# A change to a kernel

A Trainium2 kernel in raw Bass. Each change is traced through the code before it is run; then its result is given, and at the end why.

## The inputs

From the reference program:

~~~python
D_MODEL = 1024
BATCH = 1
SEQ = 512
DEPTH = 2
N_MIXERS = 2
N_MLA_LAYERS = (DEPTH + 1) // 2
N_DIFF_LAYERS = DEPTH // 2
MLA_NOPE = 128
MLA_ROPE = 64
MLA_V = 128
MLA_HEADS = D_MODEL // MLA_V
MLA_Q_LORA = 384
MLA_KV_LORA = 256
MLA_ROPE_THETA = 10000.0
DIFF_HEAD_DIM = 64
DIFF_HEADS = D_MODEL // (2 * DIFF_HEAD_DIM)
DIFF_ROT_DIM = DIFF_HEAD_DIM // 4
ROPE_THETA = 500000.0
D_FF = 4 * D_MODEL
Q_BLOCK = 128
DEEPNORM_ALPHA = (2 * DEPTH) ** 0.25
DEEPNORM_BETA = (8 * DEPTH) ** -0.25
LN_EPS = 1e-5
RMS_EPS = 1e-6
CHUNK = 64
FOX_HEADS = 8
FOX_HEAD_DIM = D_MODEL // FOX_HEADS
RET_HEADS = 4
RET_QK_DIM = D_MODEL // RET_HEADS
RET_V_DIM = 2 * D_MODEL // RET_HEADS
D_FF_2 = -(-8 * D_MODEL // (3 * 256)) * 256
ROPE_BASE = 10000.0
EPS = 1e-6
N_FOX_LAYERS = (DEPTH + 1) // 2
N_RET_LAYERS = DEPTH // 2
_drawn_inputs = setup_inputs
def setup_inputs(seed=0):
    out = dict(first_inputs(seed))
    for name, value in second_inputs(seed + 1).items():
        if name != "x":
            out[name + "_2"] = value
    return out
def setup_inputs(seed=0):
    import zlib
    import numpy as np
    out = dict(_drawn_inputs(seed))
    spreads = {}
    factors = {'mla_q_norm': 8.0,
     'mla_kv_norm': 8.0,
     'diff_lambda_q2': 8.0,
     'diff_subln': 5.651,
     'final_norm_2': 23.687,
     'norm_ffn_2': 2.692,
     'norm_mix_2': 2.89}
    for name, (base, spread) in spreads.items():
        noise = np.random.default_rng([zlib.crc32(name.encode()), seed]).standard_normal(out[name].shape)
        drawn = base * np.exp(spread * noise) if base else spread * noise
        out[name] = __import__('jax').numpy.asarray(drawn.astype(out[name].dtype))
    for name, factor in factors.items():
        out[name] = (out[name] * factor).astype(out[name].dtype)
    return out
~~~

## The kernel

This version passes the check below. Parts that the changes do not touch are left out, as marked.

~~~python
import math
from contextlib import ExitStack
import concourse.bass as bass
import numpy as np
from concourse import mybir
F32 = mybir.dt.float32
F32R = mybir.dt.float32r
I32 = mybir.dt.int32
ACT = mybir.ActivationFunctionType
ALU = mybir.AluOpType
AX = mybir.AxisListType.X
P = 128
T = 512
TT = T // P
D = 1024
KC = D // P
PAIRS = 4
NOPE, ROPE, MV = 128, 64, 128
QL, KVL = 384, 256
# ... lines 20 to 27 left out
MLA_SCALE = (NOPE + ROPE) ** -0.5
DIFF_SCALE = 64 ** -0.5
FOX_SCALE = 128 ** -0.5
RET_SCALE = RDK ** -0.5
SLOT = 3 * 384 + 2 * 512
QUARTERS = 4
# ... lines 34 to 50 left out
    for bank, places in DIFF_SCORES if t == "diff" else PLAIN_SCORES:
# ... lines 52 to 68 left out
TAIL_COUNT = {x: n + 1 for n, x in enumerate(TAIL)}
# ... lines 70 to 82 left out
RET_LAST_BANKS = (6, 7, 4, 5, 0, 1, 2, 3)
def output_slot(p):
    return 0 if p == PAIRS - 1 else 5
def values_bank(head):
# ... lines 87 to 93 stand in the diff
        return (2, 3)[j]
    if t == "mla":
        return (6, 7)[j] if p == 0 else 6
    return (5, 6)[j]
# ... lines 98 to 111 left out
def plan():
    units, blocks = [], []
    def unit(name, dmas=1):
        units.append((name, dmas))
    def done(name, *parts):
        blocks.extend((name, x) for x in parts)
    unit("kv"), done("kv", 0, 1)
    unit("pe", 3), done("pe", 0, 1)
# ... lines 120 to 126 stand in the diff
        for which, n in TAIL:
            done(names[which], n)
    def relu_mlp(t):
        for g in range(G1 + 1):
            if g < G1:
                unit(f"{t}.u{g}"), done(f"{t}.u{g}", 0, 1)
            if g:
                unit(f"{t}.d{g - 1}")
# ... lines 135 to 214 left out
def after(names, by=1):
# ... lines 216 to 219 left out
def memory(nc, ctx, dram):
# ... lines 221 to 229 left out
    def upto(name, n):
        return sem(name), n + COUNTED.get(name, (name, 0))[1]
    m.sem, m.upto = sem, upto
    m.bank = [ctx.enter_context(nc.psum_tensor(f"bank{n}", [P, 512], F32)) for n in range(8)]
# ... lines 234 to 238 left out
    m.sq = tok[:, :].rearrange("p (k t) -> p k t", k=KC)
# ... lines 240 to 246 left out
    def view(at, n, a=None):
        w = work[:, at:at + n]
        return w if a is None else w.rearrange("p (a b) -> p a b", a=a)
    m.rows = view(0, P)
    m.q, m.k, m.v = view(0, 1024, 2), view(1024, 1024, 2), view(2048, 1024, TT)
    m.q_pe, m.k_pe = view(3072, 512), view(3584, 512)
    m.probs, m.probs2, m.turned = view(4096, 1280), view(5376, 1280), view(6656, 1280)
# ... lines 254 to 260 stand in the diff
    m.squares, m.centered = view(4096, D), view(4096 + D, 2 * D, 2)
    m.rb_q = view(9472, 512)
    m.pos, m.ang, m.turns = view(9984, 512), view(10496, 512), view(11008, 512)
    m.rb = sb("rstd_rows", [P, T])
    m.rope_cos, m.rope_sin = sb("rope_cos", [P, T]), sb("rope_sin", [P, T])
    m.consts = sb("consts", [P, 6 * P + 4])
    m.ident, m.mask, m.tri = m.consts[:, 0:P], m.consts[:, P:5 * P], m.consts[:, 5 * P:6 * P]
    m.rope_cols = m.consts[:, 6 * P:6 * P + 4]
    m.ones = sb("ones", [P, P])
    m.cols = sb("cols", [P, NROWS])
    m.eps = sb("eps", [P, 3])
    m.std, m.rcol = sb("std", [P, 2 * TT]), sb("rstd_cols", [P, 2 * TT])
# ... lines 273 to 284 left out
    at = ROWS[name][0] + n
    return m.cols[:, at:at + 1]
def weight(m, names, width, kc):
    s = slot(names)
    return tuple(w[:, s, 0:width].rearrange("p (k n) -> p k n", k=kc) for w in (m.w_hi, m.w_lo))
def sp_program(m, sp):
    d, s = m.dram, m.sem
    def raw(names, at, width, kc=None):
        v = m.w_raw[:, slot(names), at:at + width]
        return v.rearrange("p (k n) -> p k n", k=kc) if kc else v
    def load(names, parts, i=None):
        if INDEX[names[0]] >= 2:
            sp.wait_ge(*m.upto("w_lo_ready", along(i, [QUARTERS * (INDEX[n] - 1) for n in names])))
        for dst, src in parts:
            sp.dma_start(dst, src).then_inc(s(f"w_landed{slot(names)}"), 16)
    def cols(w, first, n):
        return w.rearrange("(k p) n -> p k n", p=P)[:, :, bass.ds(first, n)]
    def rows(w, first, n, c0=0, c1=D):
# ... lines 303 to 307 left out
    sp.dma_start(m.consts[:, :], d["c_square"]).then_inc(s("consts_in"), 16)
    wide(["kv"], d["mla_w_dkv"][0], [0])
    for t in range(TT):
        sp.dma_start(m.x[:, t, :], d["x"][0, t * P:(t + 1) * P, :]).then_inc(s(f"x{t}_in"), 16)
# ... lines 312 to 315 left out
    for name, (at, n) in ROWS.items():
        v = d[name]
        v = v.rearrange("l (k p) -> (l k) p", p=P)
        sp.dma_start(m.rows[at:at + n, :], v).then_inc(s("rows_in"), 16)
    sp.dma_start(m.pos.bitcast(I32), d["positions"].broadcast_to([P, T])).then_inc(s("pos_in"), 16)
    wide(["cq"], d["mla_w_dq"][0], [P])
    def layernorm_rows(which, layer):
        sp.dma_start(m.gain, d[f"ln_{which}_g"][layer:layer + 1, :].broadcast_to([P, D])).then_inc(s("ln_rows_in"), 16)
        sp.dma_start(m.shift, d[f"ln_{which}_b"][layer:layer + 1, :].broadcast_to([P, D])).then_inc(s("ln_rows_in"), 16)
    def rms_row(row):
        sp.dma_start(m.gain_2[:, :], row.broadcast_to([P, D])).then_inc(s("gain_in"), 16)
    def mla_pair(p):
        n = [f"mla.p{p}"]
        uq = raw(n, 0, 1152, 3)
        parts = [(uq[:, :, at:at + width], cols(d["mla_w_uq"][0], p * 2 * (NOPE + ROPE) + first, width)) for at, first, width in
                 ((0, 0, NOPE), (NOPE, NOPE + ROPE, NOPE), (2 * NOPE, NOPE, ROPE), (2 * NOPE + ROPE, 2 * NOPE + ROPE, ROPE))]
        load(n, parts + [(raw(n, 1152, 1024, 2), cols(d["mla_w_ukv"][0], p * 512, 512))])
    mla_pair(0)
    for n, x in enumerate(("q1", "k1", "q2", "k2")):
        sp.dma_start(m.lam_in[:, n, :], d[f"diff_lambda_{x}"].broadcast_to([P, 64])).then_inc(s("lam_in"), 16)
    sp.dma_start(m.wf[:, :, :], cols(d["fox_w_in_2"][0], 3 * D, 8)).then_inc(s("wf_in"), 16)
    sp.dma_start(m.b_f[:, :], d["fox_b_f_2"].broadcast_to([P, 8])).then_inc(s("wf_in"), 16)
    rms_row(d["norm_mix_2"][0:1, :])
# ... lines 339 to 345 stand in the diff
    def relu_mlp(t, layer, beside):
        up, down = d["ffn_w_up"][layer], d["ffn_w_down"][layer]
        wide([f"{t}.u0"], up, [0])
# ... lines 349 to 351 left out
        with sp.Fori(0, G1 - 2) as i:
# ... lines 353 to 381 left out
    def beside_ffn0():
        sp.wait_ge(*m.upto("mla_rope_made", 2))
        sp.dma_start(m.pos.bitcast(I32), d["positions"].broadcast_to([P, T])).then_inc(s("pos_in"), 16)
        sp.wait_ge(*m.upto("ln0_done", TT))
        layernorm_rows("ffn", 0)
    def beside_diff():
        sp.wait_ge(*m.upto("ln1_done", TT))
        layernorm_rows("mix", 1)
    def beside_ffn1():
        sp.wait_ge(*m.upto("ln2_done", TT))
# ... lines 392 to 398 left out
    sp.wait_ge(*m.upto("ln3_done", TT))
    sp.dma_start(m.sel[0:64, :, :], d["c_sel"]).then_inc(s("sel_in"), 16)
    sp.wait_ge(*m.upto("fox_normed", TT))
# ... lines 402 to 409 left out
    def beside_sw0():
        sp.wait_ge(*m.upto("sw0_normed", TT))
        rms_row(d["norm_mix_2"][1:2, :])
        sp.dma_start(m.ret_angles, d["c_angles"]).then_inc(s("ret_tables_in"), 16)
    def beside_sw1():
        sp.wait_ge(*m.upto("sw1_normed", TT))
# ... lines 416 to 421 left out
        at = (lambda first, width: along(i, [first + width * h for h in hs]) if i is not None else first + width * hs[0])
# ... lines 423 to 429 left out
    def ret_out(hs, i=None):
        for half in range(2):
            names = [f"ret.o{half}{h}" for h in hs]
            first = i * 4 if i is not None else 4 * hs[0]
# ... lines 434 to 440 left out
    for name, part, first in (("v10", 1, 2 * D), ("g00", 0, 4 * D), ("g10", 1, 4 * D)):
# ... lines 442 to 470 left out
def pe_weights(m, pe, names, i=None, parts=QUARTERS):
    pe.wait_ge(*m.upto("w_lo_ready", along(i, [QUARTERS * INDEX[n] + parts for n in names])))
def pe_features(m, out, w, c0, x, kc):
    mm = m.nc.tensor.matmul
    for k in range(kc):
        hi, lo = w[0][:, k, c0:c0 + P], w[1][:, k, c0:c0 + P]
        mm(out, hi, x[0][:, k, :], start=k == 0, stop=False)
        mm(out, hi, x[1][:, k, :], start=False, stop=False)
        last = mm(out, lo, x[0][:, k, :], start=False, stop=k == kc - 1)
    last.then_inc(m.sem("blocks_done"), 1)
# ... lines 481 to 486 left out
        last = mm(out, lo, w[0][:, k, c0:c0 + n], start=False, stop=k == kc - 1)
# ... lines 488 to 500 left out
                last.then_inc(m.sem("blocks_done"), 1)
# ... lines 502 to 527 left out
def pe_input(m, pe, t, made, source, added, count, unit, turned=False, beside=None):
    for half in range(2):
        if half or not turned:
            pe_input_turn(m, pe, t, made, source, half)
        pe.wait_ge(*m.upto(added, count - 2))
# ... lines 533 to 535 left out
def pe_last_groups(m, pe, t, groups, beside, beside_at):
# ... lines 537 to 539 left out
    for which, n in TAIL:
        at, w = 2 * ((groups - 2 + which) % 2), weight(m, [names[which]], 2048, 2)
# ... lines 542 to 560 left out
        else:
            if (which, n) == (1, 1):
                pe_weights(m, pe, [names[1]])
            last = pe_tokens(m, out, w, x, 2, n // 2, 512, 512 * (n % 2))
        last.then_inc(s("blocks_done"), 1)
def residual_tile(m):
# ... lines 567 to 579 stand in the diff
    h = (m.h_hi, m.h_lo)
    pe.wait_ge(*m.upto("consts_in", 16))
    for t in range(TT):
        pe.wait_ge(*m.upto(f"x{t}_in", 16))
        for k in range(KC):
            last = nc.tensor.transpose(b[k][:, t * P:(t + 1) * P], m.x[:, t, k * P:(k + 1) * P], m.ident)
            if t == TT - 1:
                last.then_inc(s("x_turned"), 1)
    pe_weights(m, pe, ["kv"])
    pe.wait_ge(*m.upto("mla_h_lo", 2))
    pe_first_blocks(m, pe, "mla", [(b[j][:, :], weight(m, ["kv"], 2048, KC), j * P) for j in range(2)])
# ... lines 591 to 607 stand in the diff
    for kbs in ((0,), (1, 3), (2,)):
        for kb in kbs:
            bank, at = TURN_AT[kb]
            for q in range(kb, TT):
                src = m.probs[:, PACKED[q] + kb * P:PACKED[q] + kb * P + P]
                last = nc.tensor.transpose(b[bank][:, at + (q - kb) * P:at + (q - kb) * P + P], src, m.ident)
        last.then_inc(s(f"{t}_turned"), 1)
# ... lines 615 to 628 left out
        last = mm(out[:, kb * P:T], m.v[:, kb, j * P:(j + 1) * P], m.turned[:, TURNED[kb]:TURNED[kb] + w],
                  start=n == 0, stop=n == 3, skip_group_check=True)
    last.then_inc(s(f"{t}_values"), 1)
def pe_scores(m, pe, t, head):
    s, b, mm = m.sem, m.bank, m.nc.tensor.matmul
    p, j = head // 2, head % 2
    first = 2 if head == 0 and t != "mla" else head + 1
    pe.wait_ge(*m.upto(f"{t}_q_in", first))
# ... lines 637 to 644 stand in the diff
    if head:
        pe.wait_ge(*m.upto(f"{t}_turned_in", 3 * head))
    if t == "diff":
        places = {(q, n): (bank, at) for q, n, bank, at, _ in score_tiles("diff")}
        for q, n in DIFF_ISSUE:
            bank, at = places[q, n]
            w, half = (q + 1) * P, slice(64 * n, 64 * n + 64)
            if (q, n) == (1, 1):
                pe.wait_ge(*m.upto("diff_map0", TT * head + 1))
            mm(b[bank][:, at:at + w], m.q[half, j, q * P:(q + 1) * P], m.k[half, j, 0:w], start=True, stop=True)\
                .then_inc(s(f"diff_map{n}"), 1)
        return
    for q in range(TT):
# ... lines 658 to 663 stand in the diff
            last = mm(out, m.q_pe[half, tile], m.k_pe[half, 0:w], start=False, stop=True)
        else:
            last = mm(out, m.sel_r[0:64, head, :], m.c_rows[0:64, 0:w], start=False, stop=True)
        last.then_inc(s(f"{t}_scores"), 1)
def pe_output(m, pe, t, p, ns, heads=(0, 1)):
    s, b, mm = m.sem, m.bank, m.nc.tensor.matmul
    w = weight(m, [f"{t}.o{p}"], 2048, 2)
    banks, at = output_banks(t, p), output_slot(p)
# ... lines 672 to 682 left out
def pe_pairs(m, pe, t, before_q=None):
    s, b, mm = m.sem, m.bank, m.nc.tensor.matmul
    h = (m.h_hi, m.h_lo)
    q_lat, kv_lat = (m.act_hi[:, 2:5, :], m.act_lo[:, 2:5, :]), (m.act_hi[:, 0:2, :], m.act_lo[:, 0:2, :])
    def wait(event, n):
        pe.wait_ge(*m.upto(f"{t}_{event}", n))
    def output_added(p, bank):
        banks = output_banks(t, p)
        wait("acc", KC * p + max(n for n in range(KC) if banks[n % len(banks)] == bank) + 1)
    def unit(x, p):
        return [f"mla.p{p}" if t == "mla" else f"{t}.{x}{p}"]
    def parts(x, p):
        sl = slot(unit(x, p))
        at, n, k = (0, 1152, 3) if x == "q" else (1152, 1024, 2)
        return tuple(w[:, sl, at:at + n].rearrange("p (k n) -> p k n", k=k) for w in (m.w_hi, m.w_lo))
# ... lines 698 to 703 stand in the diff
                output_added(p - 2, 5), output_added(p - 2, 6)
        elif p and t == "mla":
            wait("q_in", 2 * p + 1)
        out = b[query_bank(t, p, j)][:, :]
        if t == "mla":
            pe_features(m, out, parts("q", p), j * NOPE, q_lat, 3)
        else:
            pe_features(m, out, weight(m, unit("q", p), 2048, KC), j * P, h, KC)
    def keys(p, j):
        out = b[key_bank(t, p, j)][:, :]
        if t == "mla":
            if p and j:
                wait("k_in", 2 * p + 1)
            pe_features(m, out, parts("k", p), j * (NOPE + MV), kv_lat, 2)
            return
        if j == 0:
            pe_weights(m, pe, unit("k", p))
        if p:
# ... lines 722 to 731 stand in the diff
        if t == "mla":
            if p and tile == 0:
                wait("k_in", 2 * p + 2)
            elif p and tile == 2:
                wait("pe_scaled", p + 1)
            w = tuple(a.rearrange("p k (j n) -> p k j n", j=2)[:, :, :, NOPE:NOPE + MV] for a in parts("k", p))
# ... lines 738 to 746 left out
        if tile == 0 and p:
            wait("k_in", 2 * p + 1)
        elif tile == 2:
            wait("k_in", 2 * p + 2 if p else 1)
        pe_tokens(m, out, weight(m, unit("v", p), 2048, KC), h, KC, tile).then_inc(s("blocks_done"), 1)
    def head_values(head):
        p = head // 2
        wait("v_in", TT * p + TT)
        if head == 0 and t == "mla":
            wait("k_in", 2)
        elif 0 < head < HEADS - 1:
            wait("o_lo", head)
        if head % 2 == 0 and p in (1, 2):
            output_added(p - 1, 7)
        pe_values(m, pe, t, head, b[values_bank(head)])
    def turn_out(head):
        if t == "diff":
            pe.wait_ge(*m.upto("diff_o_normed", head + 1))
            for q in range(TT):
                last = m.nc.tensor.transpose(b[values_bank(head)][:, q * P:(q + 1) * P], m.tmp[:, 0, q * P:(q + 1) * P], m.ident)
            last.then_inc(s("diff_o_turned"), 1)
    def output(p, ns):
        if 0 in ns:
            pe_weights(m, pe, [f"{t}.o{p}"])
            wait("v_in", TT * min(p + 2, PAIRS))
            wait("o_lo", 2 * p + 2)
# ... lines 773 to 780 stand in the diff
            gates = pe_fox_gates(m, pe) if t == "fox" else [lambda: None] * 3
            before_q()
            gates[0]()
            if t == "fox":
                pe_input_blocks(m, pe, "fox", "fox.k0", 1, (2, 3))
            else:
                keys(0, 0), keys(0, 1)
# ... lines 788 to 790 left out
            gates[2]()
            values(0, 2), values(0, 3)
        pe_scores(m, pe, t, 0)
# ... lines 794 to 804 stand in the diff
            values(p, 2), values(p, 3)
        else:
            queries(p, 0)
            pe_turn(m, pe, t, a)
            queries(p, 1)
            head_values(a)
            pe_scores(m, pe, t, c)
# ... lines 812 to 821 left out
    def attend_last():
# ... lines 823 to 833 left out
        wait("o_lo", 2 * p + 1), wait("acc", KC * p)
# ... lines 835 to 837 left out
        wait("turned_in", 3 * c + 3)
        turn_out(c)
        pe_output(m, pe, t, p, (4, 5, 6), (0,))
        wait("o_lo", 2 * p + 2)
# ... lines 842 to 879 left out
        at = 2 * (gs[0] % 2)
# ... lines 881 to 887 left out
                .then_inc(m.sem("blocks_done"), 1)
# ... lines 889 to 910 left out
        at = 2 * (gs[0] % 2)
# ... lines 912 to 918 left out
                .then_inc(m.sem("blocks_done"), 1)
# ... lines 920 to 936 left out
def pe_retention(m, pe, beside):
    s, b, mm, nc = m.sem, m.bank, m.nc.tensor.matmul, m.nc
    h = (m.h_hi, m.h_lo)
    def step(i, hs, project, attend, write=True):
        first = hs[0] == 0
# ... lines 942 to 1091 left out
def act_split(m, act, names, i=None):
    n0, sl = INDEX[names[0]], slot(names)
    width = SLOT if names[0].startswith("mla.p") else 2048
# ... lines 1095 to 1097 left out
    m.nc.scalar.activation(m.w_hi[:, sl, 0:width], m.w_raw[:, sl, 0:width], ACT.Copy).then_inc(m.sem("w_hi_ready"), 1)
def act_rope(m, act, t, steps):
    s, run = m.sem, m.nc.scalar.activation
# ... lines 1101 to 1103 left out
    run(m.rope_sin[:, :], m.ang, ACT.Sin, scale=m.rope_cols[:, c + 1:c + 2]).then_inc(s(f"{t}_rope_made"), 1)
    run(m.turns, m.ang, ACT.Abs).then_inc(s(f"{t}_rope_abs"), 1)
    act.wait_ge(*m.upto(f"{t}_rope_abs", 1))
    run(m.rope_cos[:, :], m.turns, ACT.Sin, scale=-1.0, bias=m.eps[:, 2:3]).then_inc(s(f"{t}_rope_made"), 1)
def act_start(m, act):
    s, b, run = m.sem, m.bank, m.nc.scalar.activation
    act_split(m, act, ["kv"])
    for k in range(KC):
        act.wait_ge(*m.upto("x_turned", k + 1))
        run(m.h_hi[:, k, :], b[k][:, :], ACT.Copy).then_inc(s("mla_h_hi"), 1)
    act_split(m, act, ["pe"])
    act.wait_ge(*m.upto("cols_turned", 1))
    run(m.cols[:, :], b[7][:, 0:NROWS], ACT.Copy).then_inc(s("cols_in"), 1)
    act_rope(m, act, "mla", ROPE_STEPS)
    act_split(m, act, ["cq"])
    def latent(n, bank, name, part, gain, at):
        act.wait_ge(*m.upto("blocks_done", BLOCK[name, part]))
        if n == 0:
            act.wait_ge(*m.upto("cols_in", 1))
        run(m.act_hi[:, n, :], bank[:, :], ACT.Copy, scale=col(m, gain, at)).then_inc(s("lat_hi"), 1)
        run(m.sq[:, n, :], bank[:, :], ACT.Square).then_inc(s("lat_sq"), 1)
    latent(0, b[0], "kv", 0, "mla_kv_norm", 0)
# ... lines 1126 to 1140 stand in the diff
        m.nc.scalar.activation(m.h_hi[:, 2 * j:2 * j + 2, 256 * half:256 * half + 256],
                               m.bank[4 + j][:, :].rearrange("p (k t) -> p k t", k=2), ACT.Copy).then_inc(m.sem(f"{t}_h_hi"), 1)
def act_std(m, act, t, tile, eps, bias=0.0):
    s, run = m.sem, m.nc.scalar.activation
    run(m.squares, m.x[:, tile, :], ACT.Square, bias=bias, accum_out=m.x_sq[:, tile:tile + 1]).then_inc(s(f"{t}_sq"), 1)
    act.wait_ge(*m.upto(f"{t}_sq", tile + 1))
    run(m.x_std[:, tile:tile + 1], m.x_sq[:, tile:tile + 1], ACT.Sqrt, scale=1 / D, bias=m.eps[:, eps:eps + 1]).then_inc(s(f"{t}_std"), 1)
def act_layernorm(m, act, t, to, first, second):
# ... lines 1149 to 1151 left out
    def scale(tile):
# ... lines 1153 to 1168 left out
def act_rms(m, act, t, added, complete, first, second):
    def scale(tile):
# ... lines 1171 to 1180 left out
def act_pairs(m, act, t):
    s, b, run = m.sem, m.bank, m.nc.scalar.activation
    def exps(head):
        maps = 2 if t == "diff" else 1
        for nth, (q, n, *_) in enumerate(score_tiles(t)):
# ... lines 1186 to 1188 left out
            run(out, out, ACT.Exp, scale=-1.0, bias=m.neg_max[:, row], accum_out=m.row_sum[:, row]).then_inc(s(f"{t}_exps"), 1)
    def turned(head):
        for n, w in enumerate((512, 512, 256)):
            act.wait_ge(*m.upto(f"{t}_turned", 3 * head + n + 1))
            run(m.turned[:, 512 * n:512 * n + w], b[n][:, 0:w], ACT.Copy).then_inc(s(f"{t}_turned_in"), 1)
    def head_out(head):
        act.wait_ge(*m.upto(f"{t}_values", head + 1))
        out = b[values_bank(head)]
        if t == "diff":
# ... lines 1198 to 1204 left out
            for q in range(TT):
                run(m.o_std[:, q:q + 1], m.o_sq[:, q:q + 1], ACT.Sqrt, scale=1 / P, bias=m.o_eps[:, head % 2, q:q + 1]).then_inc(s("diff_o_std"), 1)
        else:
            run(m.act_hi[:, output_slot(head // 2) + head % 2, :], out[:, :], ACT.Copy).then_inc(s(f"{t}_o_hi"), 1)
# ... lines 1209 to 1213 left out
    def values(p, half):
        names = [f"mla.p{p}" if t == "mla" else f"{t}.v{p}"]
        for tile in (2 * half, 2 * half + 1):
# ... lines 1217 to 1219 left out
            scale = m.rcol[:, tile:tile + 1] if t == "mla" else 1.0
            run(m.v[:, tile, :], src, ACT.Copy, scale=scale).then_inc(s(f"{t}_v_in"), 1)
    def split(name):
        act_split(m, act, [name])
# ... lines 1224 to 1229 stand in the diff
                act_fox_gates(m, act, lambda: split("fox.v0"), lambda: split("fox.q1"))
            else:
                split("diff.v0"), split("diff.q1")
# ... lines 1233 to 1278 left out
def act_fox_gates(m, act, split_v, split_q):
    s, b, run = m.sem, m.bank, m.nc.scalar.activation
# ... lines 1281 to 1285 left out
    run(e, e, ACT.Exp, scale=-1.0).then_inc(s("fox_gate_steps"), 1)
# ... lines 1287 to 1289 left out
def act_fox_sums(m, act):
    s, run = m.sem, m.nc.scalar.activation
    act.wait_ge(*m.upto("fox_c_turned", 1))
    act.wait_ge(*m.upto("fox_c_clear", 1))
    run(m.c_rows[0:8, :], m.bank[0][0:8, :], ACT.Copy, scale=-1.0).then_inc(s("fox_c_high"), 1)
    act.wait_ge(*m.upto("sel_in", 16))
    run(m.sel_r[0:64, :, :], m.sel[0:64, :, :], ACT.Copy).then_inc(s("fox_sel"), 1)
def act_relu_mlp(m, act, t):
    s, b, run = m.sem, m.bank, m.nc.scalar.activation
# ... lines 1299 to 1326 left out
    s, b, run = m.sem, m.bank, m.nc.scalar.activation
# ... lines 1328 to 1351 left out
def act_retention(m, act):
    s, b, run = m.sem, m.bank, m.nc.scalar.activation
    def step(i, hs, project, attend, write=True):
# ... lines 1355 to 1370 left out
        if attend:
            for c in range(4):
# ... lines 1373 to 1375 left out
                run(m.act_hi[:, c if project else RET_SLOTS[c], :], b[2 + c][:, :], ACT.Copy).then_inc(s("ret_o_hi"), 1)
# ... lines 1377 to 1403 left out
def act_program(m, act):
# ... lines 1405 to 1410 left out
    run = m.nc.scalar.activation
# ... lines 1412 to 1417 left out
    run(m.wf_hi[:, :, :], m.wf[:, :, :], ACT.Copy).then_inc(s("fox_wf_hi"), 1)
# ... lines 1419 to 1428 left out
def dve_rope(m, dve, t, n_in):
# ... lines 1430 to 1432 left out
    def done(ins):
        ins.then_inc(s(f"{t}_rope_steps"), 1)
        step[0] += 1
        if step[0] < ROPE_STEPS:
            dve.wait_ge(*m.upto(f"{t}_rope_steps", step[0]))
    dve.wait_ge(*m.upto("pos_in", 16 * n_in))
    dve.wait_ge(*m.upto("consts_in", 16))
    done(v.tensor_copy(m.ang, m.pos.bitcast(I32)))
    done(v.tensor_scalar(m.ang, m.ang, m.rope_cols[:, c:c + 1], None, ALU.mult))
    done(v.tensor_scalar(m.turns, m.ang, 1 / (2 * math.pi), ROUND, ALU.mult, ALU.add))
    done(v.tensor_scalar(m.turns, m.turns, -ROUND, None, ALU.add))
# ... lines 1444 to 1455 stand in the diff
        v.tensor_copy(swapped[32 * n:32 * n + 32, :], src[32 * (n ^ 1):32 * (n ^ 1) + 32, :]).then_inc(s(sem_steps), 1)
    v.tensor_tensor(turned, src, m.rope_cos[:, :], ALU.mult).then_inc(s(sem_steps), 1)
    dve.wait_ge(*m.upto(sem_steps, before(4)))
    v.tensor_tensor(swapped, swapped, m.rope_sin[:, :], ALU.mult).then_inc(s(sem_steps), 1)
    dve.wait_ge(*m.upto(sem_steps, before(6)))
    return v.tensor_tensor(out, turned, swapped, ALU.add)
def dve_start(m, dve):
    s, b, v = m.sem, m.bank, m.nc.vector
    v.memset(m.ones[:, :], 1.0).then_inc(s("set_up"), 1)
    for n, value in enumerate((LN_EPS, RMS_EPS, math.pi / 2)):
        v.memset(m.eps[:, n:n + 1], value).then_inc(s("set_up"), 1)
    for k in range(KC):
        dve.wait_ge(*m.upto("mla_h_hi", k + 1))
        v.tensor_tensor(m.h_lo[:, k, :], b[k][:, :], m.h_hi[:, k, :].bitcast(F32), ALU.subtract).then_inc(s("mla_h_lo"), 1)
    dve_rope(m, dve, "mla", 1)
    def latent(n, bank, gain, at):
# ... lines 1472 to 1501 stand in the diff
def dve_add_block(m, dve, t, n, bank, names, part, i, steps, first, sums=False, before=None):
    s, v = m.sem, m.nc.vector
    x = residual_block(m, t, n)
    dve.wait_ge(*m.upto("blocks_done", block_done(i, names, part)))
    if not first:
        dve.wait_ge(*m.upto(f"{t}_acc", before or along(i, [KC * (g - 1) + n + 1 for g in steps])))
# ... lines 1508 to 1510 left out
    elif first and t in POST_NORMED:
        v.scalar_tensor_tensor(out=x, in0=x, scalar=ALPHA, in1=bank[:, :], op0=ALU.mult, op1=ALU.add).then_inc(s(f"{t}_acc"), 1)
    else:
        v.tensor_tensor(x, x, bank[:, :], ALU.add).then_inc(s(f"{t}_acc"), 1)
# ... lines 1515 to 1520 left out
def dve_rms_tile(m, dve, t, tile, out, rows):
    s, v = m.sem, m.nc.vector
    dve.wait_ge(*m.upto(f"{t}_std", tile + 1))
    v.reciprocal(m.x_rstd[:, tile:tile + 1], m.x_std[:, tile:tile + 1]).then_inc(s(f"{t}_rstd"), 1)
    dve.wait_ge(*m.upto(f"{t}_rstd", tile + 1))
    if tile == 0:
        dve.wait_ge(*m.upto("gain_in", 16 * rows))
# ... lines 1528 to 1531 left out
def dve_layernorm(m, dve, add, added, complete, t, rows, to, held):
    s, v = m.sem, m.nc.vector
    def center(tile):
        add(tile)
        dve.wait_ge(*m.upto(added, complete[tile]))
        at = slice(2 * tile, 2 * tile + 1), slice(2 * tile + 1, 2 * tile + 2)
        mean = m.x_neg_mean[:, tile:tile + 1]
        v.tensor_scalar(mean, m.x_sum[:, at[0]], m.x_sum[:, at[1]], -1.0 / D, ALU.add, ALU.mult).then_inc(s(f"{t}_mean"), 1)
        dve.wait_ge(*m.upto(f"{t}_mean", tile + 1))
        if tile == 0:
            dve.wait_ge(*m.upto("ln_rows_in", 32 * rows))
        v.scalar_tensor_tensor(out=m.centered[:, tile % 2, :], in0=m.x[:, tile, :], scalar=mean, in1=m.gain, op0=ALU.add, op1=ALU.mult)\
            .then_inc(s(f"{t}_centered"), 1)
    def finish(tile):
        dve.wait_ge(*m.upto(f"{t}_std", tile + 1))
        v.reciprocal(m.x_rstd[:, tile:tile + 1], m.x_std[:, tile:tile + 1]).then_inc(s(f"{t}_rstd"), 1)
        dve.wait_ge(*m.upto(f"{t}_rstd", tile + 1))
        dve.wait_ge(*m.upto(f"{t}_centered", tile + 1))
        v.scalar_tensor_tensor(out=m.x[:, tile, :], in0=m.centered[:, tile % 2, :], scalar=m.x_rstd[:, tile:tile + 1], in1=m.shift,
                               op0=ALU.mult, op1=ALU.add).then_inc(s(f"{t}_done"), 1)
    def scale(tile):
# ... lines 1553 to 1558 left out
def dve_rms(m, dve, add, t, rows, held):
    def scale(tile):
# ... lines 1561 to 1571 left out
def dve_pairs(m, dve, t, end):
    s, b, v = m.sem, m.bank, m.nc.vector
    maps = 2 if t == "diff" else 1
    def maxima(head):
        for nth, (q, n, bank, at, _) in enumerate(score_tiles(t)):
            w, row = (q + 1) * P, slice(maps * q + n, maps * q + n + 1)
            if t == "diff":
                for a_map in range(2):
                    if DIFF_READY[bank][a_map]:
                        dve.wait_ge(*m.upto(f"diff_map{a_map}", TT * head + DIFF_READY[bank][a_map]))
            else:
                dve.wait_ge(*m.upto(f"{t}_scores", TT * head + q + 1))
            v.tensor_tensor_reduce((m.probs, m.probs2)[n][:, PACKED[q]:PACKED[q] + w], b[bank][:, at:at + w], m.mask[:, T - w:T], -1.0, -MASKED,
                                   ALU.add, ALU.min, m.neg_max[:, row]).then_inc(s(f"{t}_neg_max"), 1)
    def normalize(head, nths=range(TT)):
        for nth in nths:
            q, exps = query_tiles(t)[nth]
            dve.wait_ge(*m.upto(f"{t}_exps", TT * maps * head + exps))
            rec, out = m.row_rec[:, q:q + 1], m.probs[:, PACKED[q]:PACKED[q] + (q + 1) * P]
            v.reciprocal(rec, m.row_sum[:, maps * q + maps - 1:maps * q + maps]).then_inc(s(f"{t}_row_rec"), 1)
            dve.wait_ge(*m.upto(f"{t}_row_rec", TT * head + nth + 1))
            if t == "diff":
                ratio = m.row_rec[:, TT + q:TT + q + 1]
                v.scalar_tensor_tensor(out=ratio, in0=rec, scalar=m.lam[:, 5:6], in1=m.row_sum[:, 2 * q:2 * q + 1], op0=ALU.mult, op1=ALU.mult)\
                    .then_inc(s("diff_ratio"), 1)
                dve.wait_ge(*m.upto("diff_ratio", TT * head + nth + 1))
                v.scalar_tensor_tensor(out=out, in0=m.probs2[:, PACKED[q]:PACKED[q] + (q + 1) * P], scalar=ratio, in1=out, op0=ALU.mult, op1=ALU.add)\
                    .then_inc(s("diff_probs"), 1)
                if nth == TT - 1:
                    first = m.row_sum[:, :].rearrange("p (q n) -> p q n", n=2)[:, :, 0]
                    v.scalar_tensor_tensor(out=m.o_eps[:, head % 2, :], in0=first, scalar=RMS_EPS, in1=first, op0=ALU.mult, op1=ALU.mult)\
                        .then_inc(s("diff_o_eps"), 1)
            else:
                v.tensor_scalar(out, out, rec, None, ALU.mult).then_inc(s(f"{t}_probs"), 1)
    def take(x, p, j):
        name = f"mla.p{p}" if t == "mla" else f"{t}.{x}{p}"
        dve.wait_ge(*m.upto("blocks_done", BLOCK[name, f"{x}{j}" if t == "mla" else j]))
        bank = b[(query_bank if x == "q" else key_bank)(t, p, j)]
        out = m.q if x == "q" else m.k
        if p and j:
            if t == "diff":
                for a_map in range(2):
                    dve.wait_ge(*m.upto(f"diff_map{a_map}", TT * 2 * p))
            else:
                dve.wait_ge(*m.upto(f"{t}_scores", TT * 2 * p))
        n = 2 * p + j
        if t == "diff":
            scale = DIFF_SCALE if x == "q" else 1.0
            swapped, turned = (m.rtmp[:, 2 * (x == "k") + e, :] for e in range(2))
            if n:
                dve.wait_ge(*m.upto(f"diff_{x}_in", n))
            steps = f"diff_{x}_steps"
            v.scalar_tensor_tensor(out=turned, in0=bank[:, :], scalar=scale, in1=m.rope_cos[:, :],
                                   op0=ALU.mult, op1=ALU.mult).then_inc(s(steps), 1)
            v.stream_shuffle(swapped, bank[:, :], ROT_SWAP).then_inc(s(steps), 1)
            dve.wait_ge(*m.upto(steps, 3 * n + 2))
            v.scalar_tensor_tensor(out=swapped, in0=swapped, scalar=scale, in1=m.rope_sin[:, :], op0=ALU.mult, op1=ALU.mult).then_inc(s(steps), 1)
            dve.wait_ge(*m.upto(steps, 3 * n + 3))
            v.tensor_tensor(out[:, j, :], turned, swapped, ALU.add).then_inc(s(f"diff_{x}_in"), 1)
        elif t == "fox":
            v.tensor_scalar(out[:, j, :], bank[:, :], FOX_SCALE if x == "q" else 1.0, None, ALU.mult).then_inc(s(f"fox_{x}_in"), 1)
        else:
            rows = m.rb_q if x == "q" else m.rb[:, :]
            scale = 1.0 if x == "k" else MLA_SCALE
            v.scalar_tensor_tensor(out=out[:, j, :], in0=bank[:, :], scalar=scale, in1=rows, op0=ALU.mult, op1=ALU.mult)\
                .then_inc(s(f"{t}_{x}_in"), 1)
    def take_rotated(p):
        dve.wait_ge(*m.upto("blocks_done", BLOCK[f"mla.p{p}", "pe"]))
        if p:
            dve.wait_ge(*m.upto("mla_pe_in", p))
        v.scalar_tensor_tensor(out=m.tmp[:, 2, :], in0=b[rotated_bank(p)][:, :], scalar=MLA_SCALE, in1=m.rb_q, op0=ALU.mult, op1=ALU.mult)\
            .then_inc(s("mla_pe_scaled"), 1)
        dve.wait_ge(*m.upto("mla_pe_scaled", p + 1))
        dve_rotate(m, dve, m.q_pe, m.tmp[:, 2, :], m.tmp[:, 0, :], m.tmp[:, 1, :], "mla_pe_steps", lambda n: 6 * p + n).then_inc(s("mla_pe_in"), 1)
    def head_norm(head):
        dve.wait_ge(*m.upto("diff_o_std", TT * head + TT))
        v.reciprocal(m.o_rstd[:, :], m.o_std[:, :]).then_inc(s("diff_o_rstd"), 1)
# ... lines 1649 to 1651 left out
        v.tensor_tensor(m.tmp[:, 0, :].rearrange("p (q d) -> p q d", q=TT), b[values_bank(head)][:, :].rearrange("p (q d) -> p q d", q=TT),
                        m.o_rstd[:, :].unsqueeze(2).to_broadcast([P, TT, P]), ALU.mult).then_inc(s("diff_o_normed"), 1)
    def head_low(head):
        dve.wait_ge(*m.upto(f"{t}_o_hi", head + 1))
        at, out = output_slot(head // 2) + head % 2, b[values_bank(head)]
        if t == "diff":
            v.scalar_tensor_tensor(out=m.act_lo[:, at, :], in0=out[:, :], scalar=m.lam[:, 6:7], in1=m.act_hi[:, at, :].bitcast(F32),
                                   op0=ALU.mult, op1=ALU.subtract).then_inc(s("diff_o_lo"), 1)
        else:
            v.tensor_tensor(m.act_lo[:, at, :], out[:, :], m.act_hi[:, at, :].bitcast(F32), ALU.subtract).then_inc(s(f"{t}_o_lo"), 1)
    def added(p, n, sums=False):
        banks = output_banks(t, p)
# ... lines 1664 to 1681 stand in the diff
        else:
            maxima(c), take("q", p, 1), head_norm(a), take("k", p, 0), normalize(c), take("k", p, 1)
            head_low(a), head_norm(c), head_low(c)
        maxima(c + 1)
# ... lines 1686 to 1712 left out
def dve_fox_gates(m, dve, take):
    s, b, v = m.sem, m.bank, m.nc.vector
    v.tensor_scalar(m.c_rows[0:64, :], m.mask[0:64, :], 0.0, None, ALU.mult).then_inc(s("fox_c_clear"), 1)
    take("q", 0, 0), take("q", 0, 1)
    dve.wait_ge(*m.upto("fox_logits", 1))
    for t in range(TT):
        v.tensor_tensor(m.gate_f[:, 0, t, :], b[4][:, 8 * t:8 * t + 8], m.b_f[:, :], ALU.add).then_inc(s("fox_z"), 1)
    z, e, log_f, ln, u, rec = (m.gate_f[:, n, :, :] for n in range(6))
    dve.wait_ge(*m.upto("fox_gate_steps", 2))
    v.tensor_scalar(u, e, 1.0, None, ALU.add).then_inc(s("fox_log1p"), 1)
    dve.wait_ge(*m.upto("fox_log1p", 1))
    v.scalar_tensor_tensor(out=e, in0=u, scalar=-1.0, in1=e, op0=ALU.add, op1=ALU.subtract).then_inc(s("fox_log1p"), 1)
    v.reciprocal(rec, u).then_inc(s("fox_log1p"), 1)
    dve.wait_ge(*m.upto("fox_log1p", 3))
    v.tensor_tensor(e, e, rec, ALU.mult).then_inc(s("fox_log1p"), 1)
# ... lines 1728 to 1730 left out
    v.tensor_tensor(log_f, log_f, e, ALU.add).then_inc(s("fox_log_f"), 1)
# ... lines 1732 to 1736 left out
    v.scalar_tensor_tensor(out=m.c_rows[32:40, :], in0=b[0][0:8, :], scalar=-1.0, in1=m.c_rows[0:8, :].bitcast(F32),
                           op0=ALU.mult, op1=ALU.subtract).then_inc(s("fox_c_low"), 1)
def dve_lambda(m, dve):
    s, v = m.sem, m.nc.vector
    dve.wait_ge(*m.upto("lam_in", 64))
    for n in range(2):
# ... lines 1743 to 1745 left out
        v.tensor_reduce(m.lam[:, n:n + 1], m.lam_in[:, 2 * n, :], AX, ALU.add).then_inc(s("lam_dots"), 1)
    v.tensor_scalar(m.lam[:, 6:7], col(m, "diff_subln", 0), 1.0 - LAMBDA_INIT, None, ALU.mult).then_inc(s("lam_steps"), 1)
# ... lines 1748 to 1750 left out
    v.tensor_scalar(m.lam[:, 5:6], m.lam[:, 4:5], LAMBDA_INIT, -1.0, ALU.add, ALU.mult).then_inc(s("lam_steps"), 1)
    dve.wait_ge(*m.upto("lam_steps", 3))
def dve_last_groups(m, dve, t, groups, sums):
    base = KC * (groups - 2)
    def adder(which):
        def add(n):
            before = base + TAIL_COUNT[0, n] if which else base - KC + n + 1
# ... lines 1758 to 1795 left out
        at = 2 * (gs[0] % 2)
# ... lines 1797 to 1821 left out
def dve_retention(m, dve, end):
    s, b, v = m.sem, m.bank, m.nc.vector
    def step(i, hs, project, attend, write=True):
        def left_before(sem, per, more):
            dve.wait_ge(*m.upto(f"ret_{sem}", along(i, [per * (x - 1) + more for x in hs])))
        def take(x):
            out, scale = (m.q, 1.0) if x == "q" else (m.k, RET_SCALE)
            t = [m.rtmp[:, n, :] for n in range(4)]
            steps = s(f"ret_{x}_steps")
            def before(n):
                dve.wait_ge(steps, along(i, [3 * h + n for h in hs]))
            if x == "k":
                dve.wait_ge(*m.upto("ret_q_roped", along(i, [h + 1 for h in hs])))
            elif hs[0]:
                dve.wait_ge(*m.upto("ret_k_roped", along(i, hs)))
            for j in range(2):
                dve.wait_ge(*m.upto("blocks_done", block_done(i, [f"ret.{x}{h}" for h in hs], j)))
                bank = b[2 + j] if hs[0] == 0 and x == "k" else b[j]
                v.scalar_tensor_tensor(out=t[j], in0=bank[:, :], scalar=scale, in1=m.ret_cos, op0=ALU.mult, op1=ALU.mult).then_inc(steps, 1)
                v.scalar_tensor_tensor(out=t[2 + j], in0=bank[:, :], scalar=scale, in1=m.ret_sin, op0=ALU.mult, op1=ALU.mult)\
                    .then_inc(s(f"ret_{x}_in"), 1)
            dve.wait_ge(*m.upto(f"ret_{x}_in", along(i, [2 * h + 2 for h in hs])))
            before(2)
            v.tensor_tensor(out[:, 0, :], t[0], t[3], ALU.subtract).then_inc(steps, 1)
            v.tensor_tensor(out[:, 1, :], t[2], t[1], ALU.add).then_inc(s(f"ret_{x}_roped"), 1)
            before(3)
# ... lines 1848 to 1901 left out
        def add(n):
# ... lines 1903 to 1905 left out
        done = [0]
# ... lines 1907 to 1916 left out
def dve_end(m, dve, add, held):
    def scale(tile):
# ... lines 1919 to 1957 left out
    at = np.arange(P)
# ... lines 1959 to 1962 left out
    mla = 10000.0 ** (-np.arange(0, ROPE, 2) / ROPE)
# ... lines 1964 to 1995 left out
~~~

## The check

Each version is built for the chip and then run in the instruction-level simulator with its race detector on. The run must end, and the outputs must be finite and agree with the reference within bounds. A version can fail by a data race, a semaphore race, a deadlock, NaN or inf, wrong values, a read of memory that it has not written, or a refusal by the build. The simulator fills memory that was never written with NaN and refuses most reads of bytes that still belong to an earlier tile.

## Change 1, to the kernel above

~~~diff
--- before.py
+++ after.py
@@ -87,7 +87,7 @@
     return 3 if head == HEADS - 1 else 7
 def query_bank(t, p, j):
     if t == "mla":
-        return (5, 4)[j] if p == 0 else 5
+        return (5, 4)[j] if p < 2 else 5
     return (0, 1)[j] if p == 0 else (5, 6)[j]
 def key_bank(t, p, j):
     if t == "fox" and p == 0:
@@ -120,7 +120,7 @@
     unit("cq"), done("cq", 0, 1)
     for p in range(PAIRS + 1):
         if p < PAIRS:
-            unit(f"mla.p{p}", 5), done(f"mla.p{p}", "q0", "k0", "q1", "k1", "pe", "v0", "v1", "v2", "v3")
+            unit(f"mla.p{p}", 5), done(f"mla.p{p}", *(("q0", "k0", "q1", "k1", "pe") if p else ("k0", "k1", "pe", "q0", "q1")), "v0", "v1", "v2", "v3")
         if p:
             unit(f"mla.o{p - 1}"), done(f"mla.o{p - 1}", *range(KC))
     def last_two(names):
@@ -254,7 +254,6 @@
     m.tmp = view(7936, 1536, 3)
     m.sel = view(5376, 1024, 8)
     m.sel_r, m.c_rows = m.act_hi[:, 2:4, :].rearrange("p a (b n) -> p (a b) n", n=P), m.act_hi[:, 4, :]
-    m.diag = view(4096, TT * P, TT)
     m.rv, m.rg, m.ra, m.ry, m.rtmp = view(2048, 2048, TT), view(4096, 2048, TT), view(6144, 1280), view(7424, 2048, TT), view(9472, 2048, 4)
     m.relu, m.square = view(0, 1024, 2), view(1024, 1024, 2)
     m.silu, m.prod = view(0, 1024, 2), view(1024, 1024, 2)
@@ -339,7 +338,7 @@
     for p in range(1, PAIRS):
         mla_pair(p)
         if p == 1:
-            sp.wait_ge(*m.upto("lat_sq_summed", 3))
+            sp.wait_ge(*m.upto("lat_sums", 3))
             layernorm_rows("mix", 0)
         tall([f"mla.o{p - 1}"], d["mla_w_o"][0], [2 * p - 2])
     tall([f"mla.o{PAIRS - 1}"], d["mla_w_o"][0], [2 * PAIRS - 2])
@@ -567,13 +566,15 @@
     return lambda tile: m.x[:, tile, :]
 def normed_tile(m):
     return lambda tile: m.normed[:, tile % 2, :]
-def pe_sums(m, squares, out):
+def pe_sums(m, pe, out, chunks, start, stop):
+    for n, chunk in enumerate(chunks):
+        pe.wait_ge(*m.upto("lat_sq", chunk + 1))
+        last = m.nc.tensor.matmul(out[:, :], m.ones[:, :], m.sq[:, chunk, :], start=start and n == 0, stop=stop and n == len(chunks) - 1)
+    return last
+def pe_token_sums(m, out, chunks):
     for t in range(TT):
-        last = m.nc.tensor.matmul(out[:, t:t + 1], squares[:, t * P:(t + 1) * P], m.ones[:, 0:1], start=True, stop=True)
-    return last
-def pe_spread(m, out):
-    for t in range(TT):
-        last = m.nc.tensor.matmul(out[:, t * P:(t + 1) * P], m.ones[:, :], m.diag[:, t, :], start=True, stop=True)
+        for n, chunk in enumerate(chunks):
+            last = m.nc.tensor.matmul(out[:, t:t + 1], m.sq[:, chunk, t * P:(t + 1) * P], m.ones[:, 0:1], start=n == 0, stop=n == len(chunks) - 1)
     return last
 def pe_start(m, pe):
     s, b, nc = m.sem, m.bank, m.nc
@@ -591,17 +592,19 @@
     pe.wait_ge(*m.upto("rows_in", 16 * len(ROWS)))
     pe.wait_ge(*m.upto("mla_h_lo", KC))
     nc.tensor.transpose(b[7][:, 0:NROWS], m.rows[0:NROWS, :], m.ident[0:NROWS, 0:NROWS]).then_inc(s("cols_turned"), 1)
-    for n, name in enumerate(("pe", "cq")):
-        pe_weights(m, pe, [name])
-        for j in range(2):
-            pe_features(m, b[2 + 2 * n + j][:, :], weight(m, [name], 2048, KC), j * P, h, KC)
+    pe_weights(m, pe, ["pe"])
+    for j in range(2):
+        pe_features(m, b[2 + j][:, :], weight(m, ["pe"], 2048, KC), j * P, h, KC)
     pe.wait_ge(*m.upto("set_up", 1))
-    for n, (first, summed) in enumerate(((0, 1), (2, 3))):
-        pe.wait_ge(*m.upto("lat_sq_summed", summed))
-        pe_sums(m, m.sq[:, first, :], b[n][:, 0:TT]).then_inc(s("lat_sums"), 1)
-    for n in range(2):
-        pe.wait_ge(*m.upto("lat_diag", TT * (n + 1)))
-        pe_spread(m, b[n]).then_inc(s("lat_spread"), 1)
+    pe.wait_ge(*m.upto("cols_in", 1))
+    pe_sums(m, pe, b[6], (0, 1), True, True).then_inc(s("lat_sums"), 1)
+    pe_token_sums(m, b[7], (0, 1)).then_inc(s("lat_sums"), 1)
+    pe_weights(m, pe, ["cq"])
+    pe_features(m, b[4][:, :], weight(m, ["cq"], 2048, KC), 0, h, KC)
+    pe.wait_ge(*m.upto("lat_lo", 1))
+    pe_sums(m, pe, b[0], (2,), True, False)
+    pe_features(m, b[5][:, :], weight(m, ["cq"], 2048, KC), P, h, KC)
+    pe_sums(m, pe, b[0], (3,), False, False)
 def pe_turn(m, pe, t, head):
     s, b, nc = m.sem, m.bank, m.nc
     pe.wait_ge(*m.upto(f"{t}_probs", TT * head + TT))
@@ -637,8 +640,6 @@
     pe.wait_ge(*m.upto(f"{t}_k_in", first))
     if t == "mla":
         pe.wait_ge(*m.upto("mla_pe_in", p + 1))
-        if head == 0:
-            pe.wait_ge(*m.upto("mla_v_in", TT))
     if t == "fox" and head == 0:
         pe.wait_ge(*m.upto("fox_c_low", 1))
         pe.wait_ge(*m.upto("fox_sel", 1))
@@ -658,6 +659,8 @@
         w = (q + 1) * P
         tile = slice(q * P, (q + 1) * P)
         out = b[q][:, 0:w]
+        if t == "mla" and head == 0:
+            pe.wait_ge(*m.upto("lat_rows", 2) if q < 2 else m.upto("mla_v_in", 2 * q - 2))
         mm(out, m.q[:, j, tile], m.k[:, j, 0:w], start=True, stop=False)
         if t == "mla":
             half = slice(ROPE * j, ROPE * j + ROPE)
@@ -698,6 +701,11 @@
     def queries(p, j):
         if j == 0:
             pe_weights(m, pe, unit("q", p))
+        if t == "mla" and p < 2:
+            if p and j == 0:
+                wait("v_in", TT)
+            pe_features(m, b[query_bank(t, p, j)][:, :], parts("q", p), j * NOPE, q_lat, 3)
+            return
         if p and j == 0:
             wait("v_in", TT * p), wait("k_in", 2 * p)
             if p > 1:
@@ -722,10 +730,8 @@
             wait("q_in", 2 * p + j + 1)
         pe_features(m, out, weight(m, unit("k", p), 2048, KC), j * P, h, KC)
     def rotated_queries(p):
-        if p == 0:
-            pe.wait_ge(*m.upto("lat_rows", 2))
-        else:
-            wait("q_in", 2 * p + 2)
+        if p:
+            wait("q_in", 2 * p + (1 if p == 1 else 2))
         pe_features(m, b[rotated_bank(p)][:, :], parts("q", p), 2 * NOPE, q_lat, 3)
     def values(p, tile):
         out = b[value_bank(t, p, tile // 2)][:, 256 * (tile % 2):256 * (tile % 2) + 256]
@@ -773,8 +779,13 @@
         pe_output(m, pe, t, p, ns)
     def project_first():
         if t == "mla":
+            pe_weights(m, pe, unit("k", 0))
+            pe.wait_ge(*m.upto("lat_lo", 2))
+            pe.wait_ge(*m.upto("lat_std", 2))
+            keys(0, 0), keys(0, 1)
+            pe_sums(m, pe, b[0], (4,), False, True).then_inc(s("lat_sums"), 1)
             pe.wait_ge(*m.upto("lat_lo", 5))
-            queries(0, 0), keys(0, 0), queries(0, 1), keys(0, 1), rotated_queries(0)
+            rotated_queries(0), queries(0, 0), queries(0, 1)
             for tile in range(TT):
                 values(0, tile)
         else:
@@ -794,11 +805,19 @@
     def project_and_attend(p):
         a, c = 2 * p - 2, 2 * p - 1
         if t == "mla":
-            pe_turn(m, pe, t, a)
-            queries(p, 0), keys(p, 0)
-            head_values(a)
-            pe_scores(m, pe, t, c)
-            queries(p, 1), keys(p, 1), rotated_queries(p)
+            if p == 1:
+                queries(p, 0), keys(p, 0), queries(p, 1)
+                pe_turn(m, pe, t, a)
+                keys(p, 1)
+                head_values(a)
+                pe_scores(m, pe, t, c)
+                rotated_queries(p)
+            else:
+                pe_turn(m, pe, t, a)
+                queries(p, 0), keys(p, 0)
+                head_values(a)
+                pe_scores(m, pe, t, c)
+                queries(p, 1), keys(p, 1), rotated_queries(p)
             pe_turn(m, pe, t, c)
             values(p, 0), values(p, 1)
             head_values(c)
@@ -1126,15 +1145,13 @@
     latent(1, b[1], "kv", 1, "mla_kv_norm", 1)
     latent(2, b[3], "pe", 1, "mla_q_norm", 0)
     act_split(m, act, ["mla.p0"])
+    act.wait_ge(*m.upto("lat_sums", 2))
+    run(m.rb[:, :], b[6][:, :], ACT.Sqrt, scale=1 / KVL, bias=m.eps[:, 1:2]).then_inc(s("lat_std"), 1)
+    run(m.std[:, 0:TT], b[7][:, 0:TT], ACT.Sqrt, scale=1 / KVL, bias=m.eps[:, 1:2]).then_inc(s("lat_std"), 1)
     latent(3, b[4], "cq", 0, "mla_q_norm", 1)
     latent(4, b[5], "cq", 1, "mla_q_norm", 2)
-    for n, width in enumerate((KVL, QL)):
-        act.wait_ge(*m.upto("lat_sums", n + 1))
-        run(m.std[:, TT * n:TT * n + TT], b[n][:, 0:TT], ACT.Sqrt, scale=1 / width, bias=m.eps[:, 1:2])\
-            .then_inc(s("lat_std"), 1)
-    for n, (bank, rows) in enumerate(((b[0], m.rb[:, :]), (b[1], m.rb_q))):
-        act.wait_ge(*m.upto("lat_spread", n + 1))
-        run(rows, bank[:, :], ACT.Copy).then_inc(s("lat_rows"), 1)
+    act.wait_ge(*m.upto("lat_sums", 3))
+    run(m.rb_q, b[0][:, :], ACT.Sqrt, scale=1 / QL, bias=m.eps[:, 1:2]).then_inc(s("lat_std"), 1)
 def act_high(m, act, t, half):
     for j in range(4):
         act.wait_ge(*m.upto(f"{t}_h_turned", 4 * half + j + 1))
@@ -1224,6 +1241,7 @@
     def project_first():
         if t == "mla":
             split("mla.p1")
+            act.wait_ge(*m.upto("lat_rcol", 1))
             values(0, 0), values(0, 1)
         else:
             if t == "fox":
@@ -1444,12 +1462,6 @@
     for part in TWO_PI:
         done(v.scalar_tensor_tensor(out=m.ang, in0=m.turns, scalar=-part, in1=m.ang, op0=ALU.mult, op1=ALU.add))
     done(v.tensor_scalar(m.ang, m.ang, -3.1415925, 3.1415925, ALU.max, ALU.min))
-def dve_rstd(m, dve, t, count=1):
-    s, v = m.sem, m.nc.vector
-    v.reciprocal(m.rcol[:, 0:TT], m.std[:, 0:TT]).then_inc(s(f"{t}_rcol"), 1)
-    dve.wait_ge(*m.upto(f"{t}_rcol", count))
-    for k in range(TT):
-        v.tensor_scalar(m.diag[:, k, :], m.ident, m.rcol[:, k:k + 1], None, ALU.mult).then_inc(s(f"{t}_diag"), 1)
 def dve_rotate(m, dve, out, src, swapped, turned, sem_steps, before):
     s, v = m.sem, m.nc.vector
     for n in range(4):
@@ -1472,30 +1484,17 @@
         dve.wait_ge(*m.upto("lat_sq", n + 1))
         v.scalar_tensor_tensor(out=m.act_lo[:, n, :], in0=bank[:, :], scalar=col(m, gain, at), in1=m.act_hi[:, n, :].bitcast(F32),
                                op0=ALU.mult, op1=ALU.subtract).then_inc(s("lat_lo"), 1)
-    def sum_squares(to, n, before):
-        if before:
-            dve.wait_ge(*m.upto("lat_sq_summed", before))
-        v.tensor_tensor(m.sq[:, to, :], m.sq[:, to, :], m.sq[:, n, :], ALU.add).then_inc(s("lat_sq_summed"), 1)
     latent(0, b[0], "mla_kv_norm", 0)
     latent(1, b[1], "mla_kv_norm", 1)
-    sum_squares(0, 1, 0)
     dve.wait_ge(*m.upto("blocks_done", BLOCK["pe", 0]))
     dve.wait_ge(*m.upto("mla_rope_made", 2))
     dve_rotate(m, dve, m.k_pe, b[2][:, :], m.tmp[:, 0, :], m.tmp[:, 1, :], "k_pe_steps", lambda n: n).then_inc(s("k_pe_in"), 1)
     latent(2, b[3], "mla_q_norm", 0)
+    dve.wait_ge(*m.upto("lat_std", 2))
+    v.reciprocal(m.rb[:, :], m.rb[:, :]).then_inc(s("lat_rows"), 1)
+    v.reciprocal(m.rcol[:, 0:TT], m.std[:, 0:TT]).then_inc(s("lat_rcol"), 1)
     latent(3, b[4], "mla_q_norm", 1)
-    sum_squares(2, 3, 0)
     latent(4, b[5], "mla_q_norm", 2)
-    sum_squares(2, 4, 2)
-    for n in range(2):
-        at = TT * n
-        dve.wait_ge(*m.upto("lat_std", n + 1))
-        v.reciprocal(m.rcol[:, at:at + TT], m.std[:, at:at + TT]).then_inc(s("lat_rcol"), 1)
-        dve.wait_ge(*m.upto("lat_rcol", n + 1))
-        if n:
-            dve.wait_ge(*m.upto("lat_spread", 1))
-        for k in range(TT):
-            v.tensor_scalar(m.diag[:, k, :], m.ident, m.rcol[:, at + k:at + k + 1], None, ALU.mult).then_inc(s("lat_diag"), 1)
 def residual_block(m, t, n):
     tile, half = (n % TT, n // TT) if t == "ret" else (n // 2, n % 2)
     return m.x[:, tile, 512 * half:512 * half + 512]
@@ -1664,18 +1663,28 @@
         dve_add_block(m, dve, t, n, b[banks[n % len(banks)]], [f"{t}.o{p}"], n, None, [p], p == 0, sums)
     def project_first():
         if t == "mla":
+            dve.wait_ge(*m.upto("lat_rows", 1))
+            take("k", 0, 0), take("k", 0, 1)
+            dve.wait_ge(*m.upto("lat_std", 3))
+            v.reciprocal(m.rb_q, m.rb_q).then_inc(s("lat_rows"), 1)
             dve.wait_ge(*m.upto("lat_rows", 2))
-            take("q", 0, 0), take("k", 0, 0), take_rotated(0), take("q", 0, 1), take("k", 0, 1)
+            take_rotated(0), take("q", 0, 0), take("q", 0, 1)
         elif t == "fox":
             dve_fox_gates(m, dve, take)
         else:
             take("q", 0, 0), take("q", 0, 1), take("k", 0, 0), take("k", 0, 1)
-        maxima(0), normalize(0)
+        maxima(0)
+        if t == "mla":
+            take("q", 1, 0), take("k", 1, 0)
+        normalize(0)
     def project_and_attend(p):
         a, c = 2 * p - 2, 2 * p - 1
-        take("q", p, 0)
+        if t != "mla" or p > 1:
+            take("q", p, 0)
         if t == "mla":
-            take("k", p, 0), maxima(c), head_low(a), take("q", p, 1), normalize(c), take("k", p, 1)
+            if p > 1:
+                take("k", p, 0)
+            maxima(c), head_low(a), take("q", p, 1), normalize(c), take("k", p, 1)
             take_rotated(p), head_low(c)
         elif t == "fox":
             head_low(a), maxima(c), take("q", p, 1), take("k", p, 0), normalize(c), take("k", p, 1), head_low(c)
~~~

### Trace

1. The hunks in order.
 - `query_bank`: MLA pair 1 now uses (5, 4).
 - `plan`: the pair 0 blocks become k0, k1, pe, q0, q1.
 - `memory`: `m.diag` is dropped.
 - SP: the `layernorm_rows("mix", 0)` wait moves to `lat_sums` 3.
 - `pe_sums` and `pe_token_sums` replace the sums and the spread.
 - `pe_start`: sums go to banks 6, 7 and 0.
 - `pe_scores`: waits per q for MLA head 0.
 - `queries`: an early branch for p < 2.
 - `rotated_queries`: no wait at p = 0, and q_in 3 at p = 1.
 - PE `project_first` and `project_and_attend`: reordered.
 - ACT: Sqrt directly into `m.rb`, `m.std` and `m.rb_q`, plus a `lat_rcol` wait.
 - DVE: `dve_rstd`, `sum_squares` and the diag loop go; in-place reciprocals come; takes are reordered.

2. Block order against issue order. PE issues kv, pe 0, pe 1, cq 0, cq 1, then `keys(0, 0), keys(0, 1)`, `rotated_queries(0), queries(0, 0), queries(0, 1)`, then four values. That equals k0, k1, pe, q0, q1, v0..v3. Pair 1 issues q0, k0, q1, k1, pe, which equals the plan for p nonzero. Pairs 2 and 3 keep the old order. The `blocks_done` numbers agree.

3. Banks 6 and 7 for the KV sums. Bank 6 held a transposed x chunk; PE passed `mla_h_lo` KC, so both readers are done. Bank 7 held the turned columns, and `cols_in` 1 is waited. Does the sum read squares too early? `pe.wait_ge(*m.upto("lat_sq", chunk + 1))` gives 1, then 2, and the token sums follow on the same queue. ACT reads both banks after `lat_sums` 2. The keys overwrite them only after `lat_std` 2. These are ordered.

4. Bank 0 for the Q sum. It is first written after `lat_lo` 1; DVE's latent(0) itself waits for `lat_sq` 1, so both readers of the old data have finished. The group is start on chunk 2, then chunk 3, then chunk 4 with stop. Between them PE writes only banks 5, 6 and 7. The PSUM page scopes a `first_mm` clear to one bank, so the partial sum survives. ACT reads bank 0 after `lat_sums` 3.

5. Is there a cycle in the start? ACT waits for `lat_sums` 2 after latent 2, and PE needs `lat_sq` 2 and `cols_in` for it. PE waits for `lat_std` 2 before the keys, and ACT makes that before latent 3. ACT's wait for `lat_sums` 3 needs `lat_sq` 5, which ACT made earlier. DVE's wait for `lat_std` 3 comes after both k takes, and PE reaches the third sum without needing them. No cycle.

6. Reciprocals. `m.rb` is read in place after `lat_std` 2, and the takes wait for `lat_rows` 1. `m.rb_q` follows `lat_std` 3, with `lat_rows` 2 waited before `take_rotated(0)`. ACT's values wait for `lat_rcol` 1. The DMA into gain and shift waits for `lat_sums` 3, after every PE read of `m.sq`. The math is 1/sqrt(sum/width + eps) per column, as before.

7. Score banks at head 0. For q = 0, 1 PE waits for `lat_rows` 2, which follows `lat_std` 3, so ACT has left bank 0. For q = 2 it waits for v_in 2, for q = 3 v_in 4. `value_bank` and `rotated_bank` are left out, so whether banks 2 and 3 match these counts, and where the rotated queries of pair 0 go, cannot be read. `mla_pe_in` 1 orders the rotated read before the scores.

8. Operand buffers on DVE. After `maxima(0)`, which waits for all four scores of head 0, `take("q", 1, 0)` and `take("k", 1, 0)` write `m.q[:, 0]` and `m.k[:, 0]`. Only head 0 read those. The j = 1 takes still wait for scores 8. Ordered.

9. PE at pair 1: `queries(p, 0), keys(p, 0), queries(p, 1)`, immediately after `pe_scores(0)`. queries(1, 0) writes bank 5, last read by take q(0, 0), which is q_in 1. `pe_scores` computes `first = 2 if head == 0 and t != "mla" else head + 1`, giving 1, so q_in 1 is waited. keys(1, 0) writes bank 6, read by take k(0, 0), and k_in 1 is waited. Both are ordered.

10. queries(1, 1) now writes `query_bank("mla", 1, 1)` = 4. Bank 4 holds q(0, 1), which DVE reads in `take("q", 0, 1)` and announces as q_in 2. Which PE wait reaches q_in 2? The new branch runs `wait("v_in", TT)` only for j = 0 and returns, skipping the old `elif p and t == "mla": wait("q_in", 2 * p + 1)`.

11. Every earlier PE wait that could imply it, in turn. q_in 1 is the take before. k_in 1 and `mla_pe_in` 1 come from DVE operations earlier still, since the new order is k, k, rotated, q(0, 0), q(0, 1). `lat_rows` 2 is earlier too. v_in 4 is ACT's; ACT makes it from PE's value blocks, `lat_rcol` 1 and the split, before the exps that depend on `maxima(0)`. keys(1, 0) has no wait, as its `if p and j` is false. `pe_features` waits for nothing. `pe_weights` for mla.p1 waits for `w_lo_ready`; its producer is left out, and the printed DVE sequence here contains no such write.

12. The first PE waits that cover q_in 2 are in `pe_turn(a)` (probs 4, after `normalize(0)`) and `pe_scores(c)` (q_in 2). Both come after queries(1, 1). So PE's write with start=True to bank 4 and DVE's read of bank 4 are unordered. In a typical timing the take may be over by then, since scores and 15 matmuls lie between, but time is not an order. The PSUM page says the hardware does not arbitrate a TensorE write against a VectorE read of one bank and quadrant.

13. The remaining places. keys(1, 1) waits for k_in 3, which DVE gives before `normalize(0)`, so no deadlock. rotated_queries(1) waits for q_in 3, fitting bank 5 if `rotated_bank(1)` is 5. The output of pair 0 waits for o_lo 2, after DVE's take of q(1, 1) from bank 4. No fault is seen there.

14. Weighing. The sums, reciprocals and block counts hold. The one fault found is the dropped q_in wait ahead of the reuse of bank 4; a happens-before detector should report it whatever the timing. It would escape only if an unseen weight dependency ordered it, or if the detector looked only at simulated overlap. The forecast is a data race on PSUM bank 4 between queries(1, 1) and the take of q(0, 1).

Verdict before the run: it fails with a data race (chance of passing: 17 in 100).

### Result

The version failed with a data race.

~~~text
PsumBankConflict: PSUM bank conflict (core 0): PE WRITE(bank4) and the earlier DVE READ(bank4) both use PSUM bank 4, partitions 0-31, and nothing orders them: the earlier instruction is DVE instruction #47 and engine PE is only synchronized with DVE instructions through #46.
Prior Instruction I-12113 : DVE TensorScalarPtr wait:S[blocks_done]>=11 out=[dt.float32@work_set+512:[[11520, 128], [1, 512]]] in=[dt.float32@bank4_set:[[512, 128], [1, 512]], 0.07216878364870322, dt.float32@work_set+9472:[[11520, 128], [1, 512]]] op0=AluOpType.mult reverse0=False op1=AluOpType.mult reverse1=False apply_transpose=False is_tensor_scalar_addr=False is_scalar_tensor_tensor=True is_tensor_tensor_scan=False negate_second_output=False  update:S[softmax_q_in]++1
Current Instruction I-2867 :  PE Matmult out=[dt.float32@bank4_set:[[512, 128], [1, 512]]] in=[dt.float32r@act_hi_set+1024:[[3584, 128], [1, 512]], dt.float32r@w_hi_set+128:[[4352, 128], [1, 128]]] start_tensor_calc=True stop_tensor_calc=False tile_size=(128, 128) tile_position=(0, 0) 
~~~

## Trying a fix

Steps 10 to 12 found it: DVE instruction #47, with scale 0.0721 and `softmax_q_in`, is `take("q", 0, 1)` reading bank 4. PE, ordered only through #46, writes it in `queries(1, 1)`. The early branch must wait for q_in 2 when `p and j`.

~~~diff
--- before.py
+++ after.py
@@ -705,4 +705,6 @@
             if p and j == 0:
                 wait("v_in", TT)
+            if p and j:
+                wait("q_in", 2 * p)
             pe_features(m, b[query_bank(t, p, j)][:, :], parts("q", p), j * NOPE, q_lat, 3)
             return
~~~

At pair 1 the new wait asks for q_in 2, given by the take that reads bank 4. That take needs only blocks PE has already issued, so no cycle arises, and q_in 3 comes later on the same DVE queue. Pair 0 is untouched, and `rotated_queries(1)` still waits for q_in 3. The risk left is a second fault hidden behind this one, in the banks of the left-out `rotated_bank`, `value_bank` and `output_banks`. Chance of passing: 85 in 100.

The patched version passed the check.

The run confirms that a wait for q_in 2 ahead of `queries(1, 1)` orders the bank 4 write after the read, and the check finds no second fault; the patched version was not run on a chip. The patch cures the fault with the exact count. It gives up only PE's freedom to start that block before the take is done. The `wait("v_in", TT)` left beside it was already met in `pe_scores`.

## Why change 1 failed

In the kernel before the change, pair 1's second query block went to bank 5 and waited for q_in 3, so it could not meet the read of bank 4.

The rule comes from the message and the Trainium skill's PSUM page: a PE write and a DVE read of one bank and quadrant need an order. By that page an overlap on a chip raises an error and corrupts the read.

The trace in hindsight. Steps 10 to 12 decided it, and their counts hold on recount: q_in 2 for the take, and 9 + 6 = 15 matmuls between. Step 12 is wrong in one detail: the second PE wait that covers q_in 2 is the wait for k_in 3 in `keys(1, 1)`, ahead of `pe_scores(c)`. It too comes after `queries(1, 1)`, so the finding stands.

Step 11 rested on left-out lines for the producer of `w_lo_ready`; the message's "only synchronized with DVE instructions through #46" settles that the weights gave no order. Step 7 left `value_bank` and `rotated_bank` open, and step 13 put a condition on `rotated_bank(1)`. The patched version keeps those lines and passed, so the check finds no fault there.

To carry over. When a change moves a matmul output to another PSUM bank or skips a wait ahead of it, list the last readers of that bank and find, among the waits PE has passed by then, one that covers each of them, directly, through a later compute operation on the reader's queue, or through another engine that had itself waited for the read. A wait for the reader's preceding operation is one short.
